# A change to a kernel

A Trainium2 kernel in Tile. Each change is traced through the code before it is run; then its result is given, and at the end why.

## The inputs

From the reference program:

~~~python
D_MODEL = 1024
BATCH = 1
SEQ = 1024
DEPTH = 1
DEC_BATCH = 8
DEC_SEQ = 16
PAST_LEN = 512
CHUNK = 64
BAND_CHUNKS = 8
WINDOW = BAND_CHUNKS * CHUNK
ATT_HEADS = 16
ATT_HEAD_DIM = 64
ATT_WIDTH = ATT_HEADS * ATT_HEAD_DIM
MAX_REL = 256
SSD_WIDTH = 2 * D_MODEL
SSD_HEAD_DIM = 64
SSD_HEADS = SSD_WIDTH // SSD_HEAD_DIM
SSD_GROUPS = 4
SSD_STATE = 128
CONV_WIDTH = 4
CONV_CH = SSD_WIDTH + 2 * SSD_GROUPS * SSD_STATE
N_BRANCH = 2
EPS = 1e-6
IN_SIZES = (ATT_WIDTH, ATT_WIDTH, ATT_WIDTH, ATT_WIDTH, SSD_WIDTH, CONV_CH, SSD_HEADS, N_BRANCH * D_MODEL)
IN_DIM = sum(IN_SIZES)
IN_SPLITS = tuple(int(v) for v in np.cumsum(IN_SIZES)[:-1])
kernel_name = "hybrid_chunkband_ssd_streaming_step"
_drawn_inputs = setup_inputs
def setup_inputs(seed: int = 0) -> dict:
    key = jax.random.key(seed)
    ks = jax.random.split(key, 32)
    f32 = jnp.float32
    rows = min(WINDOW, PAST_LEN)
    nrm = lambda k, shp, sc: jax.random.normal(k, shp, f32) * sc
    dt0 = jnp.exp(jax.random.uniform(ks[20], (DEPTH, SSD_HEADS), f32, np.log(1e-3), np.log(1e-1)))
    return {
        "x_prompt": nrm(ks[0], (BATCH, SEQ, D_MODEL), 1.0),
        "x_sample": nrm(ks[1], (DEC_BATCH, DEC_SEQ, D_MODEL), 1.0),
        "c_prompt": nrm(ks[2], (BATCH, D_MODEL), 1.0),
        "c_sample": nrm(ks[3], (DEC_BATCH, D_MODEL), 1.0),
        "cache_k": nrm(ks[4], (DEPTH, DEC_BATCH, rows, ATT_HEADS, ATT_HEAD_DIM), 1.0),
        "cache_v": nrm(ks[5], (DEPTH, DEC_BATCH, rows, ATT_HEADS, ATT_HEAD_DIM), 1.0),
        "state_conv": nrm(ks[6], (DEPTH, DEC_BATCH, CONV_WIDTH - 1, CONV_CH), 1.0),
        "state_ssm": nrm(ks[7], (DEPTH, DEC_BATCH, SSD_HEADS, SSD_HEAD_DIM, SSD_STATE), 0.5),
        "norm_g": 1.0 + nrm(ks[8], (DEPTH, D_MODEL), 0.02),
        "w_ada": nrm(ks[9], (DEPTH, D_MODEL, 3 * D_MODEL), 0.5 * D_MODEL ** -0.5),
        "b_ada": nrm(ks[10], (DEPTH, 3 * D_MODEL), 0.01),
        "w_in": nrm(ks[11], (DEPTH, D_MODEL, IN_DIM), D_MODEL ** -0.5),
        "q_norm_g": 1.0 + nrm(ks[12], (DEPTH, ATT_HEAD_DIM), 0.02),
        "k_norm_g": 1.0 + nrm(ks[13], (DEPTH, ATT_HEAD_DIM), 0.02),
        "rel_bias": nrm(ks[14], (DEPTH, ATT_HEADS, 2 * MAX_REL + 1), 0.1),
        "w_att_proj": nrm(ks[15], (DEPTH, ATT_WIDTH, D_MODEL), ATT_WIDTH ** -0.5),
        "conv_w": nrm(ks[16], (DEPTH, CONV_WIDTH, CONV_CH), CONV_WIDTH ** -0.5),
        "conv_b": nrm(ks[17], (DEPTH, CONV_CH), 0.01),
        "dt_bias": dt0 + jnp.log(-jnp.expm1(-dt0)),
        "a_log": jnp.log(jax.random.uniform(ks[18], (DEPTH, SSD_HEADS), f32, 1.0, 16.0)),
        "d_skip": 1.0 + nrm(ks[19], (DEPTH, SSD_HEADS), 0.1),
        "ssd_norm_g": 1.0 + nrm(ks[21], (DEPTH, SSD_WIDTH), 0.02),
        "w_ssd_proj": nrm(ks[22], (DEPTH, SSD_WIDTH, D_MODEL), SSD_WIDTH ** -0.5),
        "w_out": nrm(ks[23], (DEPTH, D_MODEL, D_MODEL), D_MODEL ** -0.5),
    }
def setup_inputs(seed=0):
    import zlib
    import numpy as np
    out = dict(_drawn_inputs(seed))
    spreads = {}
    factors = {'cache_k': 8.0,
     'cache_v': 7.56,
     'q_norm_g': 8.0,
     'k_norm_g': 2.81,
     'rel_bias': 8.0,
     'conv_b': 3.789,
     'd_skip': 4.985,
     'ssd_norm_g': 8.0}
    for name, (base, spread) in spreads.items():
        noise = np.random.default_rng([zlib.crc32(name.encode()), seed]).standard_normal(out[name].shape)
        drawn = base * np.exp(spread * noise) if base else spread * noise
        out[name] = __import__('jax').numpy.asarray(drawn.astype(out[name].dtype))
    for name, factor in factors.items():
        out[name] = (out[name] * factor).astype(out[name].dtype)
    return out
~~~

## The kernel

This version passes the check below. Parts that the changes do not touch are left out, as marked.

~~~python
from contextlib import ExitStack
import concourse.bass as bass
import concourse.tile as tile
from concourse import mybir
from concourse._compat import with_exitstack
F32 = mybir.dt.float32
F32R = mybir.dt.float32r
AF = mybir.ActivationFunctionType
ALU = mybir.AluOpType
P = 128
D = 1024
KT = D // P
NP = 1024
NB = 8
NS = 16
NT = NP + NB * NS
G3 = NT // 3
NH = 16
HD = 64
NU = NH // 2
NPAIR = 16
NG = 4
PPG = NPAIR // NG
NCV = 24
HALO = 3
RW = HALO + NP + NB * (HALO + NS)
EPS = 1e-6
AHEAD = 2
GATED = (0, 1, 2, 4, 5, 6, 8, 9, 10, 13)
BIG = -1e30
COLS = 53184
QCOLS = 1024
VCOLS = 6 * 1024
RCOLS = 16 * NT + 4 * 1024 + 1280 + 32
FCOLS = COLS - RCOLS - QCOLS - VCOLS
NQ = 3 * P
C_ID, C_U, C_UB, C_ONE, C_BLK, C_BM, C_SEL, C_S4, C_BM4 = 0, 128, 256, 384, 512, 640, 648, 680, 712
NCONST = 716
PARAMS = [("norm_g", KT), ("b_ada", 24), ("conv_w", NCV * 4), ("conv_b", NCV), ("qk_g", 2), ("dskip", NPAIR),
          ("ssd_g", NPAIR), ("dt_bias", 32), ("a_log", 32)]
NPAR = sum(w for _, w in PARAMS)
class NoSlot(Exception):
    pass
class Arena:
    def __init__(self, base, cols):
        self.base = base
        self.cols = cols
        self.live = {}
        self.freed = []
        self.clock = 0
    def set_layout(self, start, spec):
        slots = {}
        at = start
        for tag, n, size in spec:
            slots[tag] = []
            for _ in range(n):
                slots[tag].append((at, size))
                at += size
        assert at <= self.cols, at
        return slots
    def alloc(self, slots, tag, cols):
        best = None
        for at, size in slots[tag]:
            assert cols <= size, (tag, cols, size)
            if any(a < at + size and at < a + s for a, s in self.live.items()):
                continue
            age = 0
            for a, s, t in self.freed:
                if a < at + size and at < a + s:
                    age = max(age, t)
            if best is None or age < best[0]:
                best = (age, at, size)
        if best is None:
            raise NoSlot(f"{tag}: {sorted(self.live.items())}")
        _, at, size = best
        self.live[at] = size
        return at
    def release(self, at):
        size = self.live.pop(at)
        self.clock += 1
        self.freed = [(a, s, t) for a, s, t in self.freed if not (at <= a and a + s <= at + size)]
        self.freed.append((at, size, self.clock))
class Buf:
    def __init__(self, arena, at, cols):
        self.arena, self.at, self.cols = arena, at, cols
        v = arena.base[:, at:at + cols]
        if v.dtype == F32R:
            self.r, self.ap = v, v.bitcast(F32)
        else:
            self.ap = v
    def free(self):
        self.arena.release(self.at)
@with_exitstack
def trunk_kernel(ctx: ExitStack, tc: tile.TileContext, h):
    nc = tc.nc
    sb = ctx.enter_context(tc.tile_pool(name="sb", bufs=1))
    psd = ctx.enter_context(tc.tile_pool(name="psd", bufs=2, space=bass.MemoryType.PSUM))
    psg = ctx.enter_context(tc.tile_pool(name="psg", bufs=4, space=bass.MemoryType.PSUM))
    pss = ctx.enter_context(tc.tile_pool(name="pss", bufs=1, space=bass.MemoryType.PSUM))
    drp = ctx.enter_context(tc.tile_pool(name="drp", bufs=1, space=bass.MemoryType.DRAM))
    base = sb.tile([P, FCOLS], F32, name="arena")
    arena = Arena(base, FCOLS)
    rbase = sb.tile([P, RCOLS], F32R, name="rarena")
    rarena = Arena(rbase, RCOLS)
    class Part:
        def __init__(self, name, cols, side):
            self.name, self.cols, self.side = name, cols, side
            self.arena, self.pool = Arena(None, cols), None
        def phase(self, name, dtype):
            assert not self.arena.live
            self.close()
            with tc.using_default_side(self.side):
                self.pool = tc.tile_pool(name=f"{self.name}_{name}", bufs=1)
                self.arena.base = self.pool.__enter__().tile([P, self.cols], dtype, name=f"{self.name}a_{name}")
        def close(self):
            if self.pool is not None:
                self.pool.__exit__(None, None, None)
    qpart, vpart = Part("q", QCOLS, "left"), Part("v", VCOLS, "right")
    qarena, varena = qpart.arena, vpart.arena
    q_phase, v_phase = qpart.phase, vpart.phase
    ctx.callback(qpart.close)
    ctx.callback(vpart.close)
    uid = [0]
    def nm(s):
        uid[0] += 1
        return f"{s}{uid[0]}"
    def pg(cols=512):
        return psg.tile([P, 512], F32, tag="g", name=nm("g"))[:, :cols]
    fixed = [0]
    def fix(cols):
        a = fixed[0]
        fixed[0] += cols
        return base[:, a:a + cols]
    cst = fix(NCONST)
    cpar = fix(NPAR)
    par, at = {}, 0
    for n, w in PARAMS:
        par[n] = cpar[:, at:at + w]
        at += w
    sel_r = rbase[:, RCOLS - 32:]
    silc = fix(KT * 32)
    modt = fix(24 * 9)
    amod = fix(KT * 9)
    cwh, cbh = par["conv_w"], par["conv_b"]
    nega = fix(32)
    eps1 = fix(1)
    fixed[0] = (fixed[0] + 31) // 32 * 32
    ident = cst[:, C_ID:C_ID + P]
    upper = cst[:, C_U:C_U + P]
    upperb = cst[:, C_UB:C_UB + P]
    ones = cst[:, C_ONE:C_ONE + P]
    blk = cst[:, C_BLK:C_BLK + P]
    bmask = cst[:, C_BM:C_BM + NB]
    sel = cst[:, C_SEL:C_SEL + 32]
    sel4 = cst[:, C_S4:C_S4 + 9]
    s4i = cst[:, C_S4:C_S4 + 32]
    bmask4 = cst[:, C_BM4:C_BM4 + 4]
    H0 = 0
    W0 = H0 + 16 * NT
    Z0 = fixed[0] + 2 * 1024
    XW = 3 * 288 + 2 * 256
    L_RAW = arena.set_layout(fixed[0], [("raw", 2, 1024)])
    L_ATT = arena.set_layout(Z0, [("Q", 1, 18 * P), ("T", 5, NT), ("S", 8, 640), ("U", 2, 640), ("K", 4, 512), ("q", 2, 256), ("d", 2, 256),
                                  ("p", 2, 128), ("n", 2, 36 + 3 * 16), ("t", 4, 14)])
    L_ATT["Z"] = L_ATT["T"][2:]
    L_SSD = arena.set_layout(Z0, [("X", 1, XW), ("R", 2, 1184), ("t", 8, 36), ("pad", 1, 576), ("T", 9, NT), ("Y", 1, 1184), ("H", 1, 1024),
                                  ("g", 3, G3)])
    L_HEAD = dict(L_SSD, T=[x for x in L_SSD["T"] if x[0] + x[1] <= Z0 + 7 * NT], Y=[])
    L_START = arena.set_layout(Z0, [("T", 11, NT), ("ada", 5, 1024), ("e", 2, 256), ("t", 2, 40)])
    L_TAIL = arena.set_layout(Z0, [("T", 15, NT)])
    L_SM = arena.set_layout(Z0 + 15 * NT, [("e", 2, 384)])
    L_H = rarena.set_layout(H0, [("h", 16, NT)])
    L_W = rarena.set_layout(W0, [("w", 4, 1024)])
    L_WA = rarena.set_layout(W0, [("w", 2, 1024)])
    L_QR = rarena.set_layout(W0 + 2 * 1024, [("q", 3, 1024)])
    L_Q = qarena.set_layout(0, [("q", 1, 1024)])
    L_ST = rarena.set_layout(W0 + 4 * 1024, [("b", 4, P), ("s", 2, P), ("x", 2, 2 * P)])
    L_W3 = varena.set_layout(0, [("w", 2, 3 * 1024)])
    L_QS = qarena.set_layout(0, [("ada", 1, 1024)])
    L_VA = varena.set_layout(0, [("ada", 6, 1024)])
    L_VT = varena.set_layout(0, [("T", 5, 1184)])
    v_open = [False]
    def alloc(lay, tag, cols):
        if lay is L_Q:
            try:
                return alloc(L_QR, tag, cols)
            except NoSlot:
                pass
        if lay is L_SSD and tag == "H":
            try:
                return Buf(qarena, qarena.alloc(L_QS, "ada", cols), cols)
            except NoSlot:
                pass
        if lay is L_Q or lay is L_QS:
            return Buf(qarena, qarena.alloc(lay, tag, cols), cols)
        if lay is L_W3 or lay is L_VT or lay is L_VA:
            return Buf(varena, varena.alloc(lay, tag, cols), cols)
        if lay is L_H or lay is L_W or lay is L_WA or lay is L_QR or lay is L_ST:
            return Buf(rarena, rarena.alloc(lay, tag, cols), cols)
        if (lay is L_SSD or lay is L_HEAD or lay is L_TAIL) and tag == "T" or lay is L_HEAD and tag == "Y":
            if v_open[0]:
                try:
                    return alloc(L_VT, "T", cols)
                except NoSlot:
                    pass
        return Buf(arena, arena.alloc(lay, tag, cols), cols)
    q_phase("start", F32)
    v_phase("start", F32)
    blocked = [""]
    def walloc(lay, tag, cols):
        while True:
            try:
                return alloc(lay, tag, cols)
            except NoSlot as x:
                blocked[0] = str(x)
                yield None
    x0_ = Z0
    xv = []
    for w in (288, 288, 288, 256, 256):
# ... lines 220 to 224 left out
    late = tc.keep_in_program_order
    att_d = drp.tile([NU, P, NT], F32, name="att_d")
    y_d = drp.tile([NPAIR, P, NT], F32, name="y_d")
    acs_d = drp.tile([32, NT], F32, name="acs_d")
    eacs_d = drp.tile([32, NT], F32, name="eacs_d")
    dt_d = drp.tile([64, NT], F32, name="dt_d")
    gate_d = drp.tile([16, P, NT], F32, name="gate_d")
    def rsqrt_small(v):
        nc.gpsimd.memset(v[2], -0.5)
        nc.gpsimd.tensor_tensor(v[1], v[0], v[2], ALU.pow)
        for _ in range(2):
            nc.gpsimd.tensor_tensor(v[2], v[1], v[1], ALU.mult)
            nc.gpsimd.tensor_tensor(v[2], v[2], v[0], ALU.mult)
            nc.gpsimd.tensor_scalar(v[2], v[2], -0.5, 1.5, ALU.mult, ALU.add)
            nc.gpsimd.tensor_tensor(v[1], v[1], v[2], ALU.mult)
# ... lines 240 to 243 left out
    def job(*raw):
        jobs.append([len(parts) + i for i in range(len(raw))])
        parts.extend(raw)
    def w_ahead():
        while not hold[0] and loaded[0] < len(parts) and len(wraw) < 2:
            b = alloc(L_RAW, "raw", 1024)
            dma(b.ap, parts[loaded[0]])
            wraw[loaded[0]] = b
            loaded[0] += 1
    def w_split(i, keep=lambda x: x):
        n = len(jobs[i])
        if i not in wsplit:
            lay = L_W3 if n == 3 else L_WA if 1 < i < jobs_att[0] else L_W
            hi = alloc(lay, "w", n * 1024)
# ... lines 258 to 264 left out
        w_ahead()
        b = wraw.pop(jobs[i][j])
        c = slice(j * 1024, (j + 1) * 1024)
        keep(nc.scalar.activation(hi.r[:, c], b.ap, AF.Copy))
# ... lines 269 to 272 left out
    def w_left(i):
        return i < len(jobs) and (i not in wsplit or wsplit[i][2] < len(jobs[i]))
    def get_w(i):
        while w_left(i):
            w_split(i)
        return wsplit[i][:2]
    def w_wait(i):
        while w_left(i):
            try:
                w_split(i)
            except NoSlot as x:
                blocked[0] = str(x)
                yield None
        return wsplit[i][:2]
    def w_next(i):
        if w_left(i + 1):
            try:
                w_split(i + 1)
            except NoSlot:
                pass
    def w_done(i):
        hi, lo, _ = wsplit.pop(i)
        hi.free()
        lo.free()
# ... lines 297 to 308 left out
    def dense(ops, evict, nk=KT, outs=1, last=False, wide=False, order=(0, 1, 2), other=False):
# ... lines 310 to 312 left out
        def mm(ps, o, g, k, parts=(0, 1)):
            tok = slice(g * G3, (g + 1) * G3)
            wc = slice((k * outs + o) * P, (k * outs + o + 1) * P)
            kh, kl = ops[k]
            if 0 in parts:
                nc.tensor.matmul(ps, hi.r[:, wc], kh.r[:, tok], start=k == 0, stop=False)
                nc.tensor.matmul(ps, hi.r[:, wc], kl.r[:, tok], start=False, stop=False)
            if 1 in parts:
                nc.tensor.matmul(ps, lo.r[:, wc], kh.r[:, tok], start=False, stop=k == nk - 1)
        for o in range(outs):
            if wide or (last and o == outs - 1):
                if wide or other:
                    acc = [pg(G3) for _ in range(3)]
                else:
                    sp = pss.tile([P, 2, 512], F32, tag="s", name=nm("s"))
                    acc = [psd.tile([P, G3], F32, tag="d", name=nm("d")) for _ in range(2)] + [sp[:, 0, :G3]]
# ... lines 329 to 343 left out
            for g in order:
                if g == 2 and att_left[0] == 0:
                    ps = pss.tile([P, 2, 512], F32, tag="s", name=nm("s"))[:, 0, :G3]
                else:
                    ps = psd.tile([P, G3], F32, tag="d", name=nm("d"))
# ... lines 349 to 358 left out
    def dense_tok(evict):
# ... lines 360 to 362 left out
        for t in range(9):
            ps = psd.tile([P, NQ], F32, tag="d", name=nm("d"))
# ... lines 365 to 387 left out
    def ada_load(k):
        ws = [alloc(L_VA if 2 < k < 6 else L_QS if (k, i) == (2, 1) else L_START, "ada", 1024) for i in range(2)]
        for i, w in enumerate(ws):
            dma(w.ap, h["wada1"][k][:, i * 1024:(i + 1) * 1024])
        wada.append(ws)
# ... lines 393 to 428 left out
    def mod_cols(ps, w, width, late=late):
        for k in range(KT):
            j = k % 4
            c, o = divmod(k, KT // len(w))
            o *= width
            late(nc.tensor.matmul(ps[32 * j:32 * j + 32, :], s3[:, k, :], w[c].ap[:, o:o + width], start=k < 4, stop=k >= 4,
                                  tile_position=(0, 32 * j)))
    def mod_sum(p2, me, js, late=late):
        for i, j in enumerate(js):
            late(nc.tensor.matmul(p2[:, 9 * i:9 * i + 9], me[:, i * P:(i + 1) * P], sel4, start=True, stop=True))
    def mod_bias(p2, js, late=late):
        for i, j in enumerate(js):
            late(nc.vector.tensor_scalar(m3[:, j, :], p2[:, 9 * i:9 * i + 9], par["b_ada"][:, j:j + 1], None, ALU.add))
    ms = {}
    def mod_a(k):
        w = wada[k]
        ps = pg(256)
        me = ms[k] = alloc(L_START, "e", 256)
        mod_cols(ps, w, 256)
        for x in w:
            x.free()
        late(nc.scalar.activation(me.ap, ps, AF.Copy))
        if k + 6 < KT:
            ada_load(k + 6)
    p2s = {}
    def mod_b(k):
        p2 = p2s[k] = pg(18)
        me = ms.pop(k)
        mod_sum(p2, me.ap, (k, 8 + k))
        me.free()
    def mod_c(k):
        p2 = p2s.pop(k)
        mod_bias(p2, (k,))
        late(nc.vector.tensor_scalar(a3[:, k, :], p2[:, 9:18], par["b_ada"][:, 8 + k:9 + k], par["norm_g"][:, k:k + 1], ALU.add, ALU.mult))
    def samples(x):
        return x.ap[:, NP:].rearrange("p (b q) -> p b q", q=NS)
    def norm_x(k, eng):
        x = xs_in[k]
        late(eng.tensor_tensor(x.ap, x.ap, rbc.ap, ALU.mult))
    ht = {}
    def h_samples(k):
        x, t = xs_in[k], alloc(L_START, "T", NT)
        ht[k] = t
        ts_ = samples(t)
        late(nc.vector.tensor_tensor(ts_, samples(x), a3[:, k, 1:].unsqueeze(2).to_broadcast([P, NB, NS]), ALU.mult))
        late(nc.vector.tensor_tensor(ts_, ts_, m3[:, k, 1:].unsqueeze(2).to_broadcast([P, NB, NS]), ALU.add))
    def h_high(k, cuts=(slice(0, NP),), full=True):
        x, t = xs_in[k], ht[k]
        for c in cuts:
            late(nc.scalar.activation(hhi[k].r[:, c], x.ap[:, c], AF.Identity, scale=a3[:, k, 0:1], bias=m3[:, k, 0:1]))
        if full:
            late(nc.scalar.activation(t.ap[:, :NP], x.ap[:, :NP], AF.Identity, scale=a3[:, k, 0:1], bias=m3[:, k, 0:1]))
        else:
            late(nc.vector.tensor_scalar(t.ap[:, :NP], x.ap[:, :NP], a3[:, k, 0:1], m3[:, k, 0:1], ALU.mult, ALU.add))
        late(nc.scalar.activation(hhi[k].r[:, NP:], t.ap[:, NP:], AF.Copy))
        x.free()
    def h_low(k):
        late(nc.vector.tensor_tensor(hlo[k].r, ht[k].ap, hhi[k].ap, ALU.subtract))
        ht.pop(k).free()
    first = []
    w01 = []
    def start_mm(k, wpart, hop, units=(0, 1)):
        for i in units:
            if i and wpart:
                continue
            n = 64 if i else P
            for g in range(3):
                late(nc.tensor.matmul(first[3 * i + g], w01[i][wpart].r[:, k * n:k * n + n], hop[k].r[:, groups[g]],
                                      start=k == 0 and wpart == 0 and hop is hhi, stop=k == KT - 1 and hop is hlo))
# ... lines 498 to 506 left out
    for _ in range(2):
# ... lines 508 to 510 left out
    for _ in range(2):
# ... lines 512 to 529 left out
        ps = pg(G3)
# ... lines 531 to 540 left out
    for ps, tok in zip(rp, groups):
# ... lines 542 to 544 left out
    sp = pss.tile([P, 2, 512], F32, tag="s", name=nm("s"))
    for i in range(6):
        first.append(sp[:, i, :G3] if i < 2 else psd.tile([P, G3], F32, tag="d", name=nm("d")) if i < 4 else pg(G3))
# ... lines 548 to 575 left out
    def ev_z(z):
        def ev(o, g, tok, ps):
            nc.scalar.activation(z.ap[:, tok], ps, AF.Tanh, scale=0.5)
            nc.vector.scalar_tensor_tensor(z.ap[:, tok], z.ap[:, tok], 1.0, ps, ALU.add, ALU.mult)
        return ev
# ... lines 581 to 587 left out
    clock = [0.0]
    credit = [0.0]
    urgent, paced = [], []
    def ready(cond):
        while not cond():
            yield -1.0
    def until(t):
        while clock[0] < t:
            yield -1.0
    def pause(t):
        yield from until(clock[0] + t)
    def stored(*bufs):
        def wait():
            yield from pause(9000)
            for b in bufs:
                b.free()
        urgent.append(wait())
    def step(lst):
        for g in list(lst):
            try:
                c = next(g)
            except StopIteration:
                lst.remove(g)
                return True
            if c is not None and c >= 0:
                clock[0] += c
                credit[0] -= c
                return True
        return False
    def run(items):
        idle = 0
        for dgen, up, pp, ratio in items:
            urgent.extend(up)
            paced.extend(pp)
            while True:
# ... lines 623 to 634 left out
                else:
                    clock[0] += 100.0
                    idle += 1
                    assert idle < 1000, "stuck " + blocked[0]
        while urgent or paced:
            if step(urgent) or step(paced):
                idle = 0
            else:
                clock[0] += 100.0
                idle += 1
                assert idle < 1000, "stuck " + blocked[0]
    def token_sums(w32, rows, s, dst):
        ps = pg(G3)
        for g in range(3):
            nc.tensor.matmul(ps[32 * g:32 * g + 32, :], w32, s.ap[:, g * G3:(g + 1) * G3], start=True, stop=True,
                             tile_position=(0, 32 * g))
        nc.scalar.activation(s.ap[:96, :G3], ps[:96, :], AF.Copy)
        yield 1280
        for g in range(3):
            dma(dst[:, g * G3:(g + 1) * G3], s.ap[32 * g:32 * g + rows, :G3])
        s.free()
    def rsqrt_dram(d0, d1, nrow, width, b):
        n = nrow * 9
        v = [b.ap[:, i * n:(i + 1) * n] for i in range(3)]
        yield from pause(2300)
        dma(v[0], d0.rearrange("a b -> (a b)").rearrange("(p j) -> p j", p=P))
        nc.gpsimd.tensor_scalar(v[0], v[0], 1.0 / width, EPS, ALU.mult, ALU.add)
        rsqrt_small(v)
        yield from pause(6500 + 220 * n)
        dma(d1.rearrange("a b -> (a b)").rearrange("(p j) -> p j", p=P), v[1])
        b.free()
        yield from pause(2300)
    sfree = [0.0]
    zs = {0: z_first}
    def attention(u):
        st = {"n": 0}
        lay = L_ATT
        big = "Z" if u == NU - 1 else "T"
        def dense_gen():
# ... lines 674 to 677 left out
            def ev(t, ps):
                c = qk.ap[:, 2 * t * P:2 * (t + 1) * P]
                nc.scalar.activation(c, ps[:, :2 * P], AF.Copy)
                s = alloc(lay, "q", 2 * P)
                nc.scalar.activation(s.ap, ps[:, :2 * P], AF.Square)
                nc.vector.tensor_copy(v.ap[:, t * P:(t + 1) * P], ps[:, 2 * P:])
                nc.vector.tensor_reduce(nb.ap[:, 4 * t:4 * t + 4], s.ap.rearrange("p (h d) -> p h d", d=HD), mybir.AxisListType.X, ALU.add)
                s.free()
                st["n"] = t + 1
            yield from dense_tok(ev)
            dma(h["out_v"][u], v.ap[:, 512:])
            if u == NU - 1:
                v_phase("ssd", F32)
                v_open[0] = True
                return
            z = zs[u + 1] = yield from walloc(lay, "Z" if u + 1 == NU - 1 else "T", NT)
            yield from dense(hops, ev_z(z))
        def prelude():
            bias = []
            for i, (t0, n) in enumerate(((0, 4), (4, 4), (8, 1))):
                yield from ready(lambda: st["n"] >= t0 + n)
                qk, nb = st["qk"], st["nb"]
                yield from pause(1300)
                w = 4 * n
                ss = nb.ap[:, 4 * t0:4 * t0 + w]
                v = [ss] + [nb.ap[:, 36 + j * 16:36 + j * 16 + w] for j in range(2)]
                nc.gpsimd.tensor_scalar(ss, ss, 1.0 / HD, EPS, ALU.mult, ALU.add)
                rsqrt_small(v)
                x = qk.ap[:, 2 * t0 * P:2 * (t0 + n) * P].rearrange("p (h d) -> p h d", d=HD)
                nc.gpsimd.tensor_tensor(x, x, v[1].unsqueeze(2).to_broadcast([P, w, HD]), ALU.mult)
                yield from pause(2600 + 190 * w + 640 * n)
                if i == 0:
# ... lines 710 to 720 left out
                if i < 2:
                    tok = slice(t0 * P, (t0 + n) * P)
                    for j, (hi, lo) in enumerate(((qh, ql), (kh, kl))):
                        g = par["qk_g"][:, j:j + 1]
                        ps = pg()
                        for s in range(n):
                            o = (2 * (t0 + s) + j) * P
                            nc.tensor.transpose(ps[:, s * P:(s + 1) * P], qk.ap[:, o:o + P], ident)
                        nc.scalar.activation(hi.r[:, tok], ps, AF.Copy, scale=g)
# ... lines 730 to 734 left out
                else:
                    ps = pg(2 * P)
                    for j in range(2):
                        nc.tensor.transpose(ps[:, j * P:(j + 1) * P], qk.ap[:, (16 + j) * P:(17 + j) * P], ident)
                    q4 = qd.ap.rearrange("p (b e s) -> p b e s", e=2, s=NS)
                    for e in range(2):
                        hs = slice(HD * e, HD * e + HD)
                        nc.scalar.activation(q4[hs, :, e, :], ps[hs, :P].rearrange("p (b s) -> p b s", s=NS), AF.Copy,
                                             scale=par["qk_g"][hs, 0:1])
                    nc.scalar.activation(ko.ap[:, 512:], ps[:, P:], AF.Copy, scale=par["qk_g"][:, 1:2])
                    yield 218
# ... lines 746 to 750 left out
                    st["sm"] = ko, qd, q4
                    st["z"] = zs[u]
                    st["left"] = 2
                    st["t"] = clock[0] + 800
        def done():
            st["left"] -= 1
            att_left[0] -= 1
            if st["left"] == 0:
                dma(att_d[u], st["z"].ap)
                for n in ("z", "v"):
                    st[n].free()
        def exps(p, sm_, e):
            nc.scalar.activation(p, p, AF.Exp, bias=sm_[:, 4 + e:5 + e], scale=-1.0, accum_out=sm_[:, 6 + e:7 + e])
            nc.vector.reciprocal(sm_[:, 8 + e:9 + e], sm_[:, 6 + e:7 + e])
            nc.vector.tensor_scalar(p, p, sm_[:, 8 + e:9 + e], None, ALU.mult)
        def negated(p, least, ps, bap):
            late(nc.vector.tensor_tensor_reduce(p, ps, bap, -1.0, 3.0e38, ALU.add, ALU.min, least))
        def transposed(p, pt, nt):
            for j in range(0, nt, 4):
                n = min(4, nt - j)
                ps = pg()
                for s in range(n):
                    nc.tensor.transpose(ps[:, s * P:(s + 1) * P], p.ap[:, (j + s) * P:(j + s + 1) * P], ident)
                if j == 0:
                    nc.scalar.activation(pt.ap[:, j * P:(j + n) * P], ps[:, :n * P], AF.Copy)
                else:
                    nc.vector.tensor_copy(pt.ap[:, j * P:(j + n) * P], ps[:, :n * P])
            p.free()
        def prompt():
            yield from ready(lambda: "left" in st)
            yield from until(st["t"])
            qh, ql, kh, kl = st["ops"]
            v, z, bias = (st[n] for n in ("v", "z", "bias"))
            prev = None
            for m in range(9):
                n = min(m, 4) + 1
                np_ = min(m - 1, 4) + 1
                pr, pts = [], []
                if m < 8:
                    for e in range(2):
                        pr.append([(yield from walloc(lay, "S", 640)), 0])
                    sm_ = yield from walloc(lay, "t", 14)
                    cols = [(0, 320), (320, 320)] if n == 5 else [(0, n * P)]
                    qs = slice(m * P, m * P + P)
                    for a, (c, w) in enumerate(cols):
                        yield from until(sfree[0])
                        ps = pss.tile([P, 2, 512], F32, tag="s", name=nm("s"))
                        kk = slice((m + 1 - n) * P + c, (m + 1 - n) * P + c + w)
                        for i, (x, y) in enumerate(((qh, kh), (qh, kl), (ql, kh))):
                            for e in range(2):
                                hs = slice(HD * e, HD * e + HD)
                                nc.tensor.matmul(ps[:, e, :w], x.r[hs, qs], y.r[hs, kk], start=i == 0, stop=i == 2)
                        for e in range(2):
                            b = bias[e].ap[:, (5 - n) * P + c:(5 - n) * P + c + w]
                            least = sm_.ap[:, 2 * a + e:2 * a + e + 1] if n == 5 else sm_.ap[:, 4 + e:5 + e]
                            negated(pr[e][0].ap[:, c:c + w], least, ps[:, e, :w], b)
                        yield 3 * (w / 2.27 + 10)
                        sfree[0] = clock[0] + 2 * (w + 160) + 300
                    if n == 5:
                        nc.vector.tensor_tensor(sm_.ap[:, 4:6], sm_.ap[:, 0:2], sm_.ap[:, 2:4], ALU.min)
                    for e in range(2):
                        exps(pr[e][0].ap[:, :n * P], sm_.ap, e)
                        pr[e][1] = clock[0] + 3800 + 700 * e
                    sm_.free()
                if m == 7:
                    for x in st["ops"]:
                        x.free()
                    for b in bias:
                        b.free()
                if m:
                    for e in range(2):
                        pt = yield from walloc(lay, "S", 640)
                        yield from until(prev[e][1])
                        transposed(prev[e][0], pt, np_)
                        pts.append(pt)
                        yield 109 * np_
                    yield from pause(1100)
                    ps = pg(P)
                    for j in range(np_):
                        for e in range(2):
                            vc = (m - np_ + j) * P + e * HD
                            nc.tensor.matmul(ps[e * HD:e * HD + HD, :], v.ap[:, vc:vc + HD], pts[e].ap[:, j * P:(j + 1) * P],
                                             start=j == 0, stop=j == np_ - 1)
                    for x in pts:
                        x.free()
                    ms = slice((m - 1) * P, m * P)
                    nc.vector.scalar_tensor_tensor(z.ap[:, ms], ps, 0.5, z.ap[:, ms], ALU.mult, ALU.mult)
                    yield 2 * np_ * 103 + 200
                prev = pr
            done()
        def sample():
            yield from ready(lambda: "left" in st)
            ko, qdb, qd = st["sm"]
            qd = qdb.ap.rearrange("p (b c) -> p b c", c=2 * NS)
            ks = ko.ap[:, 512:]
            v, z = (st[n] for n in ("v", "z"))
            for bg in range(2):
                bs = yield from walloc(lay, "U", 640)
                dma(bs.ap, h["bias_s"][u, bg])
                kcs, vcs = [], []
                for i in range(4):
                    kc = yield from walloc(lay, "K", 512)
                    dma(kc.ap, h["kc"][u, 4 * bg + i])
                    kcs.append(kc)
                p = yield from walloc(lay, "U", 640)
                sm_ = yield from walloc(lay, "t", 14)
                yield from pause(4500)
                yield from until(sfree[0])
                ps = pss.tile([P, 2, 512], F32, tag="s", name=nm("s"))
                sv = ps.rearrange("p a c -> p (a c)")
                for i in range(4):
                    rw = slice(32 * i, 32 * i + 32)
                    late(nc.tensor.matmul(ps[rw, 0, :], qd[:, 4 * bg + i], kcs[i].ap, start=True, stop=True, tile_position=(0, 32 * i)))
                for i in range(4):
                    rw = slice(32 * i, 32 * i + 32)
                    nc.tensor.matmul(ps[rw, 1, :P], qd[:, 4 * bg + i], ks, start=True, stop=True, tile_position=(0, 32 * i))
                for x in kcs:
                    x.free()
                negated(p.ap, sm_.ap[:, 4:5], sv[:, :640], bs.ap)
                exps(p.ap, sm_.ap, 0)
                sm_.free()
                bs.free()
                yield 1400
                sfree[0] = clock[0] + 1800
                tp = clock[0] + 4000
                for i in range(4):
                    vc = yield from walloc(lay, "K", 512)
                    dma(vc.ap, h["vc"][u, 4 * bg + i])
                    vcs.append(vc)
                pt = yield from walloc(lay, "U", 640)
                yield from until(tp)
                transposed(p, pt, 5)
                yield 550
                yield from pause(1800)
                po = pg(P)
                for j in range(5):
                    for i in range(4):
                        mv = vcs[i].ap[:, j * P:(j + 1) * P] if j < 4 else v.ap[:, NP:]
                        late(nc.tensor.matmul(po[32 * i:32 * i + 32, :], pt.ap[:, j * P + 32 * i:j * P + 32 * i + 32], mv,
                                              start=j == 0, stop=j == 4, tile_position=(0, 32 * i)))
                for x in vcs:
                    x.free()
                pt.free()
                os_ = yield from walloc(lay, "p", P)
                nc.scalar.activation(os_.ap, po, AF.Copy)
                yield 1400
                yield from pause(700)
                pt2 = pg(P)
                nc.tensor.transpose(pt2, os_.ap, ident)
                os_.free()
                pv_ = pt2.rearrange("p (b e s) -> p b e s", e=2, s=NS)
                for e in range(2):
                    hs = slice(e * HD, (e + 1) * HD)
                    c = slice(NP + 64 * bg, NP + 64 * bg + 64)
                    nc.vector.scalar_tensor_tensor(
                        z.ap[hs, c].rearrange("p (b s) -> p b s", s=NS), pv_[hs, :, e, :], 0.5,
                        z.ap[hs, c].rearrange("p (b s) -> p b s", s=NS), ALU.mult, ALU.mult)
                yield 110
            ko.free()
            qdb.free()
            done()
        return dense_gen(), [prelude()], [prompt(), sample()], 0.95
    def conv_gen(i, lay, res):
        r = yield from walloc(lay, "R", RW)
# ... lines 915 to 920 left out
        def ev(o, g, tok, ps):
            if g < 2:
                nc.scalar.activation(r.ap[:, HALO + g * G3:HALO + (g + 1) * G3], ps, AF.Copy)
            else:
                n = NP - 2 * G3
                nc.scalar.activation(r.ap[:, HALO + 2 * G3:HALO + NP], ps[:, :n], AF.Copy)
                nc.scalar.activation(rs[:, :, HALO:], ps[:, n:].rearrange("p (b c) -> p b c", c=NS), AF.Copy)
        yield from dense(hops, ev)
        def conv():
# ... lines 930 to 951 left out
            y.free()
            res.append((x, clock[0] + 1700))
        urgent.append(conv())
    dts = {}
    def dt_gen():
# ... lines 957 to 960 left out
        yield from pause(3000)
        ps = pg()
        for c in range(9):
            nc.tensor.matmul(ps[:, c * 32:(c + 1) * 32], d.ap[:64, c * P:(c + 1) * P], s4i[:64], start=True, stop=True)
# ... lines 965 to 978 left out
        for n in range(17, 0, -2):
            nc.vector.scalar_tensor_tensor(a, a, 2.0 / n, e if n > 1 else y, ALU.add, ALU.mult)
            yield from pause(400)
        nc.vector.tensor_scalar(x, x, 0.0, None, ALU.max)
        nc.vector.tensor_tensor(dt, x, a, ALU.add)
        nc.scalar.activation(nega, par["a_log"], AF.Exp)
# ... lines 985 to 1024 left out
    def gate_dense(**how):
        i = ngate[0]
        ngate[0] += 1
        def ev(o, g, tok, ps):
            t = yield from walloc(L_SSD, "g", G3)
            nc.scalar.activation(t.ap, ps, AF.Tanh, scale=0.5)
            store(gate_d[i][:, tok], t.ap)
            stored(t)
        yield from dense(hops, ev, **how)
    grp = {}
    def group_dense(g, lay):
        res = grp[g] = {"b": [], "c": [], "sq": None, "st": None}
        yield from conv_gen(16 + g, lay, res["b"])
        yield from conv_gen(20 + g, lay, res["c"])
# ... lines 1039 to 1067 left out
    def ssd(p):
        st = {}
        g = p // PPG
        lay = L_SSD
# ... lines 1072 to 1087 left out
            def evz(o, g_, tok, ps):
                nc.scalar.activation(z.ap[:, tok], ps, AF.Tanh, scale=0.5)
                nc.vector.scalar_tensor_tensor(z.ap[:, tok], z.ap[:, tok], 1.0, ps, ALU.add, ALU.mult)
# ... lines 1091 to 1123 left out
        def main():
# ... lines 1125 to 1169 left out
            def masked(q):
                t = alloc(L_ST, "x", 2 * P)
                i = 2 * (q % 2)
                nc.gpsimd.tensor_tensor(t.r.rearrange("p (b n) -> p b n", n=P), xs[q // 2].ap.unsqueeze(1).to_broadcast([P, 2, P]),
                                        bmask4[:, i:i + 2].unsqueeze(2).to_broadcast([P, 2, P]), ALU.mult)
                return t
# ... lines 1176 to 1270 left out
            if p % PPG == PPG - 1:
# ... lines 1272 to 1275 left out
                r0 = drp.tile([1, NT], F32, name=nm("ya"))
                r1 = res["r"] = drp.tile([1, NT], F32, name=nm("yb"))
# ... lines 1278 to 1283 left out
    def gates_dense():
        n = 16 - len(GATED)
        for i in range(n):
            yield from gate_dense(last=i == n - 1)
    def split(t, ops):
        hi = yield from walloc(L_H, "h", NT)
        lo = yield from walloc(L_H, "h", NT)
        nc.scalar.activation(hi.r, t.ap, AF.Copy)
        yield from pause(900)
        nc.vector.tensor_tensor(lo.r, t.ap, hi.ap, ALU.subtract)
        t.free()
        ops.append((hi, lo))
    att_ops, out_ops = [], []
    ssd_ops = [[] for _ in range(NG)]
    def att_prep():
        yield from ready(lambda: ssd_all[NPAIR])
        for u in range(NU):
            t = yield from walloc(L_TAIL, "T", NT)
            dma(t.ap, att_d[u])
            yield from pause(3000)
            urgent.append(split(t, att_ops))
    def gate_loads():
        yield from ready(lambda: len(att_ops) >= NU - 1)
        for i in range(16):
            t = yield from walloc(L_TAIL, "T", NT)
            dma(t.ap, gate_d[i])
            gates.append(t)
            yield from pause(5000 if i < 2 else 10500)
# ... lines 1312 to 1328 left out
    def att_dense():
        for c in range(8):
            def ev(o, g, tok, ps, c=c):
                while len(gates) <= c:
                    blocked[0] = "gates"
                    yield None
                x = gates[c].ap[:, tok]
                nc.vector.scalar_tensor_tensor(x, x, 1.0, ps, ALU.add, ALU.mult)
            yield from dense(att_ops, ev, last=c == 7, wide=c == 0, other=True)
    def ssd_dense(g):
        for cp in range(4):
            def ev(o, g_, tok, ps, cp=cp):
                c = 2 * cp + o
                t = alloc(L_SM, "e", G3)
                nc.vector.scalar_tensor_tensor(t.ap, gates[8 + c].ap[:, tok], 1.0, ps, ALU.add, ALU.mult)
                nc.vector.tensor_tensor(gates[c].ap[:, tok], gates[c].ap[:, tok], t.ap, ALU.add)
                t.free()
                if g == NG - 1 and g_ == 2:
                    gates[8 + c].free()
                    urgent.append(split(gates[c], out_ops))
# ... lines 1349 to 1392 left out
    def head_dense():
        yield from group_dense(0, L_HEAD)
# ... lines 1395 to 1407 left out
def kernel(**inputs):
# ... lines 1409 to 1413 left out
    def lay(a):
        return np.ascontiguousarray(a)
    def kblock(w, c0, n):
        kt = w.shape[0] // P
        return w[:, c0:c0 + n].reshape(kt, P, n).transpose(1, 0, 2).reshape(P, kt * n)
    def cmaj(v):
        return v.reshape(-1, P).T
# ... lines 1421 to 1430 left out
        .reshape(KT, P, 256).transpose(1, 0, 2).reshape(P, 2048) for k in range(KT)]))
# ... lines 1432 to 1463 left out
    ar["qk_g"] = lay(np.stack([np.tile(f["q_norm_g"][0], 2), np.tile(f["k_norm_g"][0], 2)], 1))
# ... lines 1465 to 1492 left out
    ar["dt_bias"] = lay(np.tile(f["dt_bias"][0][None], (P, 1)))
    ar["a_log"] = lay(np.tile(f["a_log"][0][None], (P, 1)))
# ... lines 1495 to 1500 left out
    same = (i[:, None] // NS) == (i[None, :] // NS)
# ... lines 1502 to 1512 left out
    for n, a in ar.items():
        arrays[f"in_{n}_dram"] = a
        h[n] = nc.dram_tensor(f"in_{n}_dram", a.shape, mybir.dt.from_np(a.dtype), kind="ExternalInput").ap()
    outs = {"out_y": (KT, P, NT), "out_k": (NU, P, 640), "out_v": (NU, P, 640), "out_conv": (NCV, P, 9 * HALO),
            "out_hp": (NPAIR, P, P), "out_hs": (NPAIR, P, NB * P)}
    for n, s in outs.items():
        h[n] = nc.dram_tensor(f"{n}_dram", s, F32, kind="ExternalOutput").ap()
# ... lines 1520 to 1534 left out
    hs = r["out_hs_dram"].reshape(NPAIR, P, NB, P).transpose(2, 0, 3, 1)
# ... lines 1536 to 1538 left out
~~~

## The check

Each version is built for the chip and then run in the instruction-level simulator with its race detector on. The run must end, and the outputs must be finite and agree with the reference within bounds. A version can fail by a data race, a semaphore race, a deadlock, NaN or inf, wrong values, a read of memory that it has not written, or a refusal by the build. The simulator fills memory that was never written with NaN and refuses most reads of bytes that still belong to an earlier tile. Tile gives a tile its slot at its first write; tiles of one tag take their slots in the order in which the code first writes them, while other ready work may be reordered; a deadlock over slots is found when the kernel is built. The race detector takes semaphore waits and drains, with what follows from them, as order. Queue order serves between TensorE's matmuls and transposes, except in the row-tile case below; on another engine it does not order a compute instruction's write after an earlier compute instruction's read, whatever the distance. It also counts as data races, when nothing orders them, two engines on one PSUM bank and 32-partition quadrant, reads included; two matmuls from different row tiles of one tiling mode into one bank and quadrant; and two Pool instructions in which different Q7 cores both read or both write the same 16 partitions, the cores being counted from each operand's start partition. A wait on an engine's compute instruction covers its earlier compute instructions. Most reads of SBUF or PSUM bytes last written under another tensor's name are refused, padding included.

## Change 1, to the kernel above

~~~diff
--- before.py
+++ after.py
@@ -160,7 +160,7 @@
     Z0 = fixed[0] + 2 * 1024
     XW = 3 * 288 + 2 * 256
     L_RAW = arena.set_layout(fixed[0], [("raw", 2, 1024)])
-    L_ATT = arena.set_layout(Z0, [("Q", 1, 18 * P), ("T", 5, NT), ("S", 8, 640), ("U", 2, 640), ("K", 4, 512), ("q", 2, 256), ("d", 2, 256),
+    L_ATT = arena.set_layout(Z0, [("Q", 1, 18 * P), ("T", 5, NT), ("S", 9, 640), ("U", 2, 640), ("K", 4, 512), ("q", 1, 256), ("d", 2, 256),
                                   ("p", 2, 128), ("n", 2, 36 + 3 * 16), ("t", 4, 14)])
     L_ATT["Z"] = L_ATT["T"][2:]
     L_SSD = arena.set_layout(Z0, [("X", 1, XW), ("R", 2, 1184), ("t", 8, 36), ("pad", 1, 576), ("T", 9, NT), ("Y", 1, 1184), ("H", 1, 1024),
@@ -781,62 +781,81 @@
             yield from until(st["t"])
             qh, ql, kh, kl = st["ops"]
             v, z, bias = (st[n] for n in ("v", "z", "bias"))
-            prev = None
-            for m in range(9):
+            probs, pts, tpt = {}, {}, {}
+            def weigh(j):
+                po = pg(P)
+                n = min(j, 4) + 1
+                for i in range(n):
+                    for e in range(2):
+                        vc = (j + 1 - n + i) * P + e * HD
+                        late(nc.tensor.matmul(po[e * HD:e * HD + HD, :], v.ap[:, vc:vc + HD], pts[j][e].ap[:, i * P:(i + 1) * P],
+                                              start=i == 0, stop=i == n - 1))
+                for x in pts.pop(j):
+                    x.free()
+                return po, 2 * n * 103 + 200
+            def gated(j, po):
+                ms = slice(j * P, (j + 1) * P)
+                nc.vector.scalar_tensor_tensor(z.ap[:, ms], po, 0.5, z.ap[:, ms], ALU.mult, ALU.mult)
+            for m in range(10):
                 n = min(m, 4) + 1
-                np_ = min(m - 1, 4) + 1
-                pr, pts = [], []
+                po = None
                 if m < 8:
+                    pr = []
                     for e in range(2):
-                        pr.append([(yield from walloc(lay, "S", 640)), 0])
+                        pr.append((yield from walloc(lay, "S", 640)))
                     sm_ = yield from walloc(lay, "t", 14)
-                    cols = [(0, 320), (320, 320)] if n == 5 else [(0, n * P)]
+                    yield from until(max(sfree[0], tpt.get(m - 2, 0.0)))
+                    ps = pss.tile([P, 2, 512], F32, tag="s", name=nm("s"))
+                    cols = [(0, min(n * P, 512), [ps[:, e, :] for e in range(2)])]
+                    if n == 5:
+                        cols = [(0, 320, cols[0][2]), (320, 320, [pg() for _ in range(2)])]
                     qs = slice(m * P, m * P + P)
-                    for a, (c, w) in enumerate(cols):
-                        yield from until(sfree[0])
-                        ps = pss.tile([P, 2, 512], F32, tag="s", name=nm("s"))
+                    cost = 0
+                    for c, w, pt in cols:
                         kk = slice((m + 1 - n) * P + c, (m + 1 - n) * P + c + w)
                         for i, (x, y) in enumerate(((qh, kh), (qh, kl), (ql, kh))):
                             for e in range(2):
                                 hs = slice(HD * e, HD * e + HD)
-                                nc.tensor.matmul(ps[:, e, :w], x.r[hs, qs], y.r[hs, kk], start=i == 0, stop=i == 2)
+                                late(nc.tensor.matmul(pt[e][:, :w], x.r[hs, qs], y.r[hs, kk], start=i == 0, stop=i == 2))
+                        cost += 3 * (w / 2.27 + 10)
+                    if m > 1:
+                        po, more = weigh(m - 2)
+                        cost += more
+                    for a, (c, w, pt) in enumerate(cols):
                         for e in range(2):
                             b = bias[e].ap[:, (5 - n) * P + c:(5 - n) * P + c + w]
                             least = sm_.ap[:, 2 * a + e:2 * a + e + 1] if n == 5 else sm_.ap[:, 4 + e:5 + e]
-                            negated(pr[e][0].ap[:, c:c + w], least, ps[:, e, :w], b)
-                        yield 3 * (w / 2.27 + 10)
-                        sfree[0] = clock[0] + 2 * (w + 160) + 300
+                            negated(pr[e].ap[:, c:c + w], least, pt[e][:, :w], b)
+                    yield cost
+                    sfree[0] = clock[0] + 2 * (n * P + 160) + 300
                     if n == 5:
                         nc.vector.tensor_tensor(sm_.ap[:, 4:6], sm_.ap[:, 0:2], sm_.ap[:, 2:4], ALU.min)
                     for e in range(2):
-                        exps(pr[e][0].ap[:, :n * P], sm_.ap, e)
-                        pr[e][1] = clock[0] + 3800 + 700 * e
+                        exps(pr[e].ap[:, :n * P], sm_.ap, e)
+                    probs[m] = pr, clock[0] + 3800
                     sm_.free()
+                else:
+                    yield from until(tpt[m - 2])
+                    po, cost = weigh(m - 2)
+                    yield cost
+                if po is not None:
+                    gated(m - 2, po)
                 if m == 7:
                     for x in st["ops"]:
                         x.free()
                     for b in bias:
                         b.free()
-                if m:
+                if 0 < m < 9:
+                    n = min(m - 1, 4) + 1
+                    pts[m - 1] = []
+                    pr, t0 = probs.pop(m - 1)
                     for e in range(2):
                         pt = yield from walloc(lay, "S", 640)
-                        yield from until(prev[e][1])
-                        transposed(prev[e][0], pt, np_)
-                        pts.append(pt)
-                        yield 109 * np_
-                    yield from pause(1100)
-                    ps = pg(P)
-                    for j in range(np_):
-                        for e in range(2):
-                            vc = (m - np_ + j) * P + e * HD
-                            nc.tensor.matmul(ps[e * HD:e * HD + HD, :], v.ap[:, vc:vc + HD], pts[e].ap[:, j * P:(j + 1) * P],
-                                             start=j == 0, stop=j == np_ - 1)
-                    for x in pts:
-                        x.free()
-                    ms = slice((m - 1) * P, m * P)
-                    nc.vector.scalar_tensor_tensor(z.ap[:, ms], ps, 0.5, z.ap[:, ms], ALU.mult, ALU.mult)
-                    yield 2 * np_ * 103 + 200
-                prev = pr
+                        yield from until(t0 + 700 * e)
+                        transposed(pr[e], pt, n)
+                        pts[m - 1].append(pt)
+                        yield 109 * n
+                    tpt[m - 1] = clock[0] + 1100
             done()
         def sample():
             yield from ready(lambda: "left" in st)
~~~

### Trace

1. The hunks in order.
   - `L_ATT`: tag "S" goes from 8 to 9 slots of 640, and tag "q" from 2 to 1 of 256. Everything after "S" moves.
   - `prompt()`: `prev` becomes the dictionaries `probs`, `pts` and `tpt`. The helpers `weigh` (PSUM tag "g", reads `v` and `pts`) and `gated` (vector write to `z`) are new, and the loop runs `range(10)`.
   - Scores: one `pss` tile per block. For n == 5 the second 320 columns go to two `pg()` tiles. The score matmuls and the weighting matmuls become `late`.
   - Weighting of block m-2 sits between the scores of m and their `negated`. The `gated` write follows the yield.
   - Transposes of block m-1 end the trip and set `tpt[m-1]`.

2. Space. The parameters sum to 8+24+96+24+2+16+16+32+32 = 250. Fixed columns are 716+250+256+216+72+32+1 = 1543, rounded to 1568, so Z0 = 3616. RCOLS = 18432+4096+1280+32 = 23840, and FCOLS = 53184-23840-1024-6144 = 22176. `L_ATT` now holds 2304+5760+5760+1280+2048+256+512+256+168+56 = 18400, ending at column 22016. That is 640 bytes per partition under the arena's end, so the assert in `set_layout` holds.

3. Is one "q" slot enough? The printed user is `s = alloc(lay, "q", 2 * P)` in `ev`, with `s.free()` in the same call and no yield between. Only one is live at a time. Its new range, Z0+17152 to 17408, meets the START "ada" range (12672 to 17792), as the old range did. Any user in the omitted part of `prelude` is not visible.

4. Do the shifted ranges admit a wrong overlap? `Arena.alloc` rejects a slot that meets any live range, across layouts. All views lie in the one tile `base`, so reuse carries ordinary dependencies. "n" and "t" now meet the START "e" and "t" ranges. The allocation of "t" goes through `walloc`, which waits; that of "n" is omitted.

5. Indices by hand.
   - m = 0: n = 1, w = 128, scores, `probs[0]`. No weighting and no transposes.
   - m = 1: n = 2, w = 256. Transposes of block 0 with n = 1, then `tpt[0]`.
   - m = 2: `tpt.get(0)` is present. `weigh(0)` reads `pts[0]` with vc = 0 + 64e.
   - m = 5: n = 5, key columns from 128 to 768 in two halves. `weigh(3)` has n = 4 and v blocks 0 to 3. Transposes of block 4 have n = 5.
   - m = 7: `weigh(5)` uses v blocks 1 to 5. Then ops and bias are freed, after their last readers were written. Transposes of block 6 follow.
   - m = 8: `until(tpt[6])`, `weigh(6)`, transposes of block 7.
   - m = 9: `until(tpt[7])`, `weigh(7)` with v blocks 3 to 7, `gated(7)`, and no transposes because of `0 < m < 9`.
   - All eight blocks are gated once, and `done()` follows. The old `m - np_ + j` equals the new `j + 1 - n + i`.

6. Are all bytes written before a read? `transposed(pr[e], pt, n)` writes n*P columns and `weigh` reads exactly i < n. For n == 5, columns 0:4 of `sm_` are all written through `2 * a + e` before the ALU.min. For n < 5, `4 + e` is written directly. Both halves of `pr[e]` are filled before `exps`.

7. Does the name `pt` clash? In the score loop it is a list from `cols`, later a Buf. `weigh` refers only to `pts`, and the second loop over `cols` rebinds `pt`. The one-element `cols` is read through `cols[0][2]` before the name is rebound. No clash.

8. PSUM conflicts. The two e values contract partitions 0 to 63 and 64 to 127, which are different row tiles. The Trainium skill's PSUM page reports a collision when different row tiles write one bank and quadrant. Here e = 0 and e = 1 go to `ps[:, 0]` and `ps[:, 1]`, or to two separate `pg()` tiles, each a whole bank. In `weigh` both e values contract all 128 partitions and write separate 64-partition halves: same rows, different quadrants. `start=i == 0` clears only the quadrants written, by that page's account of `first_mm`, so interleaving e is safe.

9. Total PSUM is 2 + 4 + 2 = 8 banks, with no pool changed. At n == 5 the trip takes "g" tiles A, B and `po`, three of four. A and B are released by `negated`, written before the yield. `po` is released by `gated`, written after it.

10. Can that late release make a slot cycle? Suppose other generators write four more "g" tiles during the yield. The fourth may then wait on `gated`. `gated` needs only the `po` matmuls and `z`, both written earlier, so it does not depend on that later tile by data.
    Could program order close the loop through a `late` vector instruction? The printed one is `negated`. The paced list is stepped from its front, so this prompt normally resumes and writes `gated` before its sibling `sample` runs. A sample's `negated` reads the "s" tile, not "g". The "s" slot's previous reader is the prompt's own `negated`, written before the yield. No cycle appears.

11. Do the late matmuls put a consumer ahead of its producer? `weigh(m-2)` reads `pts[m-2]`, whose copies were written in trip m-1. The scores of m need ops written in the prelude. Nothing points forward.

12. "S" slots within a unit. At trip m the live ones are bias 2 and `ko` 1 (presumably "S"; their allocations are omitted), `probs[m-1]` 2, `pts[m-2]` 2 and the new `pr` 2, giving 9 until `sample` frees `ko`. `weigh` brings it to 7. Each transpose allocates one (8) and frees one (7). The peak of 9 fits in 9.

13. Can two units starve each other? If unit u+1 took its `ko` and its two bias buffers while unit u still ran with 6 held after freeing its own `ko`, no slot would remain. `pr` needs two, and no two would free before `weigh`, giving the "stuck" assert. The operand buffers for u+1 come from `L_QR` (3) plus `L_Q` (1), all four held by u until m == 7. If the omitted prelude lines take operands first, bias follows u's m == 7. Then u holds 4 and, until `sample` ends, its `ko`; `ko` and bias of u+1 add 3, and u's transposes reach at most 9.

14. After m == 7, u needs one spare slot per transpose. Unit u+1 enters its prompt only when `st["left"]` exists, after three prelude pauses of many thousand ticks. Unit u is stepped first in the paced list and retries first. A jam would need u+1 at trip 2 while u still waits in trip 8. The modelled delays make that unlikely, but the omitted part of `run` leaves it unproved.

15. Reuse of freed buffers. `pts.pop(j)` is freed after its matmuls are written, and a later `pr` writer on the same columns gets a tracked write-after-read wait. `v` and `z` are freed by `done()`, after `weigh(7)` and `gated(7)`. `gated` reads one PSUM tensor and one SBUF tensor on the vector engine, which is legal. `sample` touches columns of `z` from 1024 on, disjoint from `ms`.

16. Weighing. Values, indices, banks and space all close. The riskiest new access is `po`, held over a yield; it closes because `gated` depends only on earlier work. The residual risk is a jam over "S" slots between units, which would show as the stuck assert. A pass is the likelier result.

Verdict before the run: it passes the check (chance of passing: 79 in 100).

### Result

The version passed the check.

## Why change 1 passed

A near version failed with a data race:

~~~text
PsumBankConflict: PSUM bank conflict (core 0): PE WRITE(g64_1180) and the earlier PE WRITE(g64_1180) both use PSUM bank 3, partitions 0-31, and nothing orders them: the earlier instruction is PE instruction #674 and engine PE is only synchronized with PE instructions through #632. PSUM collision: two Tensor Engine matmuls from different row tiles (stationary operands at SBUF partitions 0 and 64, tiling mode 64x128) write the same PSUM bank quadrant (partitions 0-127 and 0-127) without ordering. The PE array runs different row tiles of one tiling mode concurrently; on trn2 this is NRT error 1004 (PSUM_COLLISION) at 4 or more fp32 columns per matmul and silently wrong sums at 1-2 columns.
[cut]
~~~

From that version to this one:

~~~diff
--- before.py
+++ after.py
@@ -807,7 +807,7 @@
                     yield from until(max(sfree[0], tpt.get(m - 2, 0.0)))
                     ps = pss.tile([P, 2, 512], F32, tag="s", name=nm("s"))
-                    cols = [(0, 426, ps)] if n == 5 else [(0, n * P, ps)]
+                    cols = [(0, min(n * P, 512), [ps[:, e, :] for e in range(2)])]
                     if n == 5:
-                        cols.append((426, 214, pg(428).rearrange("p (e c) -> p e c", e=2)))
+                        cols = [(0, 320, cols[0][2]), (320, 320, [pg() for _ in range(2)])]
                     qs = slice(m * P, m * P + P)
                     cost = 0
@@ -817,5 +817,5 @@
                             for e in range(2):
                                 hs = slice(HD * e, HD * e + HD)
-                                late(nc.tensor.matmul(pt[:, e, :w], x.r[hs, qs], y.r[hs, kk], start=i == 0, stop=i == 2))
+                                late(nc.tensor.matmul(pt[e][:, :w], x.r[hs, qs], y.r[hs, kk], start=i == 0, stop=i == 2))
                         cost += 3 * (w / 2.27 + 10)
                     if m > 1:
@@ -826,5 +826,5 @@
                             b = bias[e].ap[:, (5 - n) * P + c:(5 - n) * P + c + w]
                             least = sm_.ap[:, 2 * a + e:2 * a + e + 1] if n == 5 else sm_.ap[:, 4 + e:5 + e]
-                            negated(pr[e].ap[:, c:c + w], least, pt[:, e, :w], b)
+                            negated(pr[e].ap[:, c:c + w], least, pt[e][:, :w], b)
                     yield cost
                     sfree[0] = clock[0] + 2 * (n * P + 160) + 300
~~~

The easiest place to break is the second score piece at n == 5. The two values of `e` read `x.r[hs, qs]` from partitions 0 to 63 and 64 to 127, so they are different row tiles, and each writes all 128 output partitions. The rule, given both by the message and by the Trainium skill's PSUM page, is that different row tiles of one tiling mode must not write one bank and quadrant unordered. Queue order does not serve there.

The near version used `pg(428).rearrange("p (e c) -> p e c", e=2)`. Both halves, 2 × 214 × 4 = 1712 bytes, lay in one 2 KiB bank. Its message names two PE writes to `g64_1180` in bank 3, with stationary operands at partitions 0 and 64 in mode 64x128. Here `[pg() for _ in range(2)]` gives each `e` its own bank, and the matmul writes `pt[e][:, :w]`. The first piece keeps `ps[:, e, :]`, one bank per `e`.

`weigh` puts both values of `e` into one tile, but it contracts all 128 partitions and writes separate 64-partition halves, so no two row tiles meet.

The "g" tag has four slots. A block at n == 5 takes three, and `gated` depends only on earlier work, so the slot of `po` comes free.

On a chip. No chip run of this version is shown, and a pass in the simulator leaves that open.

The trace in hindsight. The forecast was right. Step 8 decided it: it names the two row tiles, the rule, and the separate banks that the near version lacked. One step is too narrow: step 14 says a jam over "S" would need u+1 at trip 2 while u waits in trip 8, but u still holds 4 slots at the transposes of trip 7 even with its own `ko` freed, and u+1 at trip 1, with its `ko`, its bias pair and `probs[0]`, would hold the other 5. The recount agrees: 18400 columns in `L_ATT`, end at 22016 of 22176, and a peak of 9 "S" slots within one unit, `ko` included. The result settles, for this build and simulator run, the slot doubts of steps 10, 13 and 14. Step 3 leaves other users of "q" unseen; steps 4, 12 and 13 rest on left-out lines (the "n" allocation, the tags of bias and `ko`, the order of operands and bias). Step 14 rests on the left-out part of `run` and on modelled delays, and step 10 on how the generators are usually stepped.

To carry over. When score matmuls that contract partitions 0 to 63 and 64 to 127 get a new PSUM tile, check that each row tile has its own bank, since fitting both outputs into 2 KiB and issuing them in program order does not make them safe.
